# A change to a kernel

A Trainium2 kernel in raw Bass. Each change is traced through the code before it is run; then its result is given, and at the end why.

## The inputs

From the reference program:

~~~python
D_MODEL = 1024
BATCH = 1
SEQ = 512
DEPTH = 2
RMS_EPS = 1e-6
SSD_D_INNER = D_MODEL
SSD_HEAD_DIM = 64
SSD_HEADS = SSD_D_INNER // SSD_HEAD_DIM
SSD_GROUPS = 2
SSD_HEADS_PER_GROUP = SSD_HEADS // SSD_GROUPS
SSD_STATE = 128
SSD_CONV = 4
SSD_CONV_DIM = SSD_D_INNER + 2 * SSD_GROUPS * SSD_STATE
SSD_CHUNK = 128
SSD_NORM_EPS = 1e-5
RET_HEADS = 4
RET_QK_DIM = D_MODEL // 2
RET_V_DIM = D_MODEL
RET_QK_HEAD = RET_QK_DIM // RET_HEADS
RET_V_HEAD = RET_V_DIM // RET_HEADS
RET_CHUNK = 128
ROPE_BASE = 10000.0
IN_WIDTHS = (SSD_D_INNER, SSD_CONV_DIM, SSD_HEADS, RET_QK_DIM, RET_QK_DIM, RET_V_DIM, RET_V_DIM)
IN_PROJ_DIM = SSD_D_INNER + SSD_CONV_DIM + SSD_HEADS + 2 * RET_QK_DIM + 2 * RET_V_DIM
MIX_WIDTH = SSD_D_INNER + RET_V_DIM
RWKV_HEAD = 64
RWKV_HEADS = D_MODEL // RWKV_HEAD
RWKV_DECAY_LORA = 64
RWKV_A_LORA = 64
RWKV_GATE_LORA = 160
RWKV_LN_EPS = 64e-5
MOE_GROUPS = 4
MOE_EXPERTS_PER_GROUP = 4
MOE_EXPERTS = MOE_GROUPS * MOE_EXPERTS_PER_GROUP
~~~

The reference program's inputs, by name, type and shape:

~~~text
x: float32 [1, 512, 1024]
norm_mix_w: float32 [2, 1024]
norm_ffn_w: float32 [2, 1024]
norm_final_w: float32 [1024]
w_in_e: float32 [1, 1024, 5648]
ssd_conv_w: float32 [1, 4, 1536]
ssd_conv_b: float32 [1, 1536]
ssd_dt_bias: float32 [1, 16]
ssd_a_log: float32 [1, 16]
ssd_d: float32 [1, 16]
ssd_norm_w: float32 [1, 1024]
w_out_e: float32 [1, 2048, 1024]
rw_mu: float32 [1, 6, 1024]
rw_wr: float32 [1, 1024, 1024]
rw_wk: float32 [1, 1024, 1024]
rw_wv: float32 [1, 1024, 1024]
rw_wo: float32 [1, 1024, 1024]
rw_w0: float32 [1, 1024]
rw_w1: float32 [1, 1024, 64]
rw_w2: float32 [1, 64, 1024]
rw_a0: float32 [1, 1024]
rw_a1: float32 [1, 1024, 64]
rw_a2: float32 [1, 64, 1024]
rw_g1: float32 [1, 1024, 160]
rw_g2: float32 [1, 160, 1024]
rw_kk: float32 [1, 1024]
rw_ka: float32 [1, 1024]
rw_rk: float32 [1, 16, 64]
rw_lnx_w: float32 [1, 1024]
rw_lnx_b: float32 [1, 1024]
moe_wg: float32 [2, 1024, 4]
moe_bg: float32 [2, 4]
moe_we: float32 [2, 1024, 16]
moe_be: float32 [2, 16]
moe_w1: float32 [2, 16, 1024, 512]
moe_w3: float32 [2, 16, 1024, 512]
moe_w2: float32 [2, 16, 512, 1024]
~~~

## The kernel

This version passes the check below. Parts that the changes do not touch are left out, as marked.

~~~python
from contextlib import ExitStack
import concourse.bass as bass
import numpy as np
from concourse import mybir
ALU = mybir.AluOpType
ACT = mybir.ActivationFunctionType
F32 = mybir.dt.float32
I32 = mybir.dt.int32
U32 = mybir.dt.uint32
AX = mybir.AxisListType
P = 128
SEQ, D = 512, 1024
NT = SEQ // P
KD = D // P
HALF = 512
DEPTH = 2
RMS_EPS = 1e-6
S_HEADS, S_HD, S_GROUPS, S_N, S_CONV = 16, 64, 2, 128, 4
S_HPG = S_HEADS // S_GROUPS
XBC_BLOCKS = (D + 2 * S_GROUPS * S_N) // P
XPAD = SEQ + S_CONV - 1
R_HEADS, R_QK, R_V = 4, 128, 256
MOV = 4
W_HEADS, W_HD, W_LORA, G_LORA = 16, 64, 64, 160
LN_EPS = 64e-5
LOG_DECAY = -float(np.exp(-0.5))
GROUPS, EPG = 4, 4
EXPERTS, FF = GROUPS * EPG, 512
# ... lines 29 to 39 left out
TABLE = MAX_VISITS + 2
ROUTER_ROWS = 32
ROUTED = GROUPS + EXPERTS
# ... lines 43 to 48 stand in the diff
K0 = Q0 + R_HEADS * R_QK
V0 = K0 + R_HEADS * R_QK
G0 = V0 + D
# ... lines 52 to 54 left out
HK = KD // 2
# ... lines 56 to 65 left out
def shape_constants():
    i = np.arange(P)
    f = np.float32
    ident = np.eye(P)
    upto = (i[:, None] <= i[None, :])
    before = (i[:, None] < i[None, :])
    after = (i[:, None] > i[None, :])
# ... lines 73 to 83 left out
    common = np.concatenate([ident, upto, before, after, same_half, half_sel, visit, np.ones((P, P)), fold, slot_of, row_of, iota16, np.tile(head, (P, 1)), more, expert_step, row_half, -2 * visit - 1], 1).astype(f)
# ... lines 85 to 88 left out
    half = R_QK // 2
# ... lines 90 to 95 left out
C_IDENT, C_UPTO, C_BEFORE, C_AFTER, C_SAME = (P * n for n in range(5))
C_HALF = 5 * P
C_VISIT = C_HALF + 2
C_ONES = C_VISIT + TABLE
C_FOLD = C_ONES + P
C_SLOT = C_FOLD + GROUPS + EXPERTS
# ... lines 102 to 116 left out
    def __init__(self, engine, sem):
        self.engine, self.sem, self.n = engine, sem, 0
    def add(self, ins):
        ins.then_inc(self.sem, 1)
        self.n += 1
        return self.n
# ... lines 123 to 127 left out
    def wait(self, n=None):
# ... lines 129 to 132 left out
class Trunk:
    def __init__(self, nc):
        self.nc, self.phase_semaphores = nc, []
    def semaphore(self, name):
        self.phase_semaphores.append(self.nc.alloc_semaphore(name))
        return self.phase_semaphores[-1]
# ... lines 139 to 151 left out
    def load(self, sp):
        for j in range(4):
            sp.dma_start(self.room13[:, 1, 2 * j:2 * j + 2], self.w13[0, j]).then_inc(self.s_w13[j], 16)
        for j in range(2):
            sp.dma_start(self.room2[:, 1, 2 * j:2 * j + 2], self.w2[0, j]).then_inc(self.s_w2[j], 16)
class Norm:
    def __init__(self, t, tag, w_col, xn, ut, ms, banks, used=(None,) * NT, ffn=False):
        self.t, self.w_col, self.xn, self.ut, self.ms, self.banks, self.used = t, w_col, xn, ut, ms, banks, used
        self.s_ms, self.s_root, self.s_inv = (t.semaphore(f"{tag}_{n}") for n in ("ms", "root", "inverse"))
        self.s_part, self.s_copied = (t.semaphore(f"{tag}_{n}") for n in ("partial_logits", "logits_copied")) if ffn else (None, None)
        self.s_xn, self.s_tr, self.s_ev = (t.semaphore(f"{tag}_{n}") for n in ("xn", "transposed", "evacuated"))
    def mean_square(self, dve, m):
        t = self.t
        t.nc.vector.tensor_tensor_reduce(self.xn[:, m, :], t.h[:, m, :], t.h[:, m, :],
                                         1.0 / D, 0.0, ALU.mult, ALU.add, self.ms[:, m:m + 1]).then_inc(self.s_ms, 1)
    def root(self, act, m):
        act.wait_ge(self.s_ms, m + 1)
        self.t.nc.scalar.activation(self.ms[:, m:m + 1], self.ms[:, m:m + 1], ACT.Sqrt, bias=self.t.eps[:, 0:1]).then_inc(self.s_root, 1)
    def squares(self, act, m, ready, count):
        act.wait_ge(ready, count)
        self.t.nc.scalar.activation(self.xn[:, m, :], self.t.h[:, m, :], ACT.Square, accum_out=self.ms[:, m:m + 1]).then_inc(self.s_ms, 1)
    def root_of_sum(self, act, m):
        act.wait_ge(self.s_ms, m + 1)
        self.t.nc.scalar.activation(self.ms[:, m:m + 1], self.ms[:, m:m + 1], ACT.Sqrt, bias=self.t.eps[:, 0:1], scale=1.0 / D).then_inc(self.s_root, 1)
    def inverse(self, dve, m):
        dve.wait_ge(self.s_root, m + 1)
        self.t.nc.vector.reciprocal(self.ms[:, m:m + 1], self.ms[:, m:m + 1]).then_inc(self.s_inv, 1)
    def scale(self, act, m):
        act.wait_ge(self.s_inv, m + 1)
        self.t.nc.scalar.activation(self.xn[:, m, :], self.t.h[:, m, :], ACT.Copy, scale=self.ms[:, m:m + 1]).then_inc(self.s_xn, 1)
    def store(self, sp, layer):
        t = self.t
        for m in range(NT):
            sp.wait_ge(self.s_xn, m + 1)
            sp.dma_start(t.xrows[m * P:(m + 1) * P, :], self.xn[:, m, :]).then_inc(t.s_rows[layer], 16)
# ... lines 187 to 203 left out
    def scale_on_vector(self, dve, m):
        dve.wait_ge(self.s_inv, m + 1)
        self.t.nc.vector.tensor_scalar(self.xn[:, m, :], self.t.h[:, m, :], self.ms[:, m:m + 1], None, ALU.mult).then_inc(self.s_xn, 1)
# ... lines 207 to 214 left out
    def copy_parts(self, act, first, last):
        act.wait_ge(self.s_part, last)
        self.t.nc.scalar.activation(self.t.parts[:, first * P:last * P], self.t.bank[PARTS[first]][:, first * P:last * P], ACT.Copy).then_inc(self.s_copied, 1)
# ... lines 218 to 233 left out
        sem = lambda n: t.semaphore(f"combine{layer}_{n}")
        self.s_row = [sem(f"row{i}") for i in range(2 * NT)]
        self.s_mask, self.s_masked, self.s_spread, self.s_turned, self.s_kept, self.s_part, self.s_add = (
            sem(n) for n in ("mask", "masked", "spread", "turned", "kept", "last_part", "added"))
# ... lines 238 to 245 left out
        self.pos, self.n_all, self.turned, self.y, self.y2 = pos, n_all, turned, y, y2
# ... lines 247 to 250 left out
        slots = lambda blocks: wide(t.common[:, C_SLOT:C_SLOT + 32 * blocks].rearrange("p (s r) -> p s r", s=blocks).unsqueeze(1), P, NT, blocks, 32)
# ... lines 252 to 272 left out
        ch.add(nc.vector.scalar_tensor_tensor(out=self.rel[0], in0=self.gone, scalar=float(FAR), in1=self.pos[:, :, :], op0=ALU.mult, op1=ALU.add))
# ... lines 274 to 322 left out
        for half in range(2):
# ... lines 324 to 328 left out
    def __init__(self, t, c, tag, w_col, xn, ut, layer, rows, w_next):
        self.t, self.w_next = t, w_next.rearrange("(k p) n -> p k n", p=P)
        ms = c.enter_context(t.nc.sbuf_tensor(f"{tag}_ms", [P, NT], F32))
        self.norm = Norm(t, tag, w_col, xn, ut, ms, Combine.PAIRS)
        self.rows = Combine(t, layer, rows)
    def sync(self, sp):
        t = self.t
        sp.wait_ge(self.rows.s_row[2 * NT - 1], 16)
        for half in range(2):
            sp.dma_start(t.ring[half][:, :, :], self.w_next[:, :, half * HALF:(half + 1) * HALF]).then_inc(t.s_wr[half], 16)
# ... lines 339 to 353 left out
    def tensor(self, pe):
        for m in range(NT):
            self.norm.transposes(pe, m)
class FirstNorm:
# ... lines 358 to 361 left out
        ms = c.enter_context(t.nc.sbuf_tensor("mix0_ms", [P, NT], F32))
        self.norm = Norm(t, "mix0", t.col("mix0"), xn, ut, ms, [(2 * m, 2 * m + 1) for m in range(NT)])
        self.root_table = c.enter_context(t.nc.sbuf_tensor("mix0_root_table", [P, 1], F32))
        self.s_eps = t.semaphore("eps_set")
    def sync(self, sp):
# ... lines 367 to 370 left out
        for what in self.LOADS:
# ... lines 372 to 379 left out
            else:
                slot = int(what[1])
                kh, c0 = ((0, 2 * HALF), (1, 2 * HALF), (0, 0), (0, HALF))[slot]
                sp.dma_start(t.ring[slot // 2][:, slot % 2 * HK:(slot % 2 + 1) * HK, :], win[:, kh * HK:(kh + 1) * HK, X0 + c0:X0 + c0 + HALF]
                             ).then_inc(t.s_win[slot], 16)
    def scalar(self, act):
        t, a, norm = self.t, self.a, self.norm
        act.dma_start(t.common[:, :], a["common"]).then_inc(t.s_const, 16)
# ... lines 388 to 393 left out
    def vector(self, dve):
        t, norm = self.t, self.norm
        for i, eps in enumerate((RMS_EPS, 1e-5, LN_EPS)):
            t.nc.vector.memset(t.eps[:, i:i + 1], eps).then_inc(self.s_eps, 1)
        for m in range(NT):
# ... lines 399 to 409 stand in the diff
        for m in range(NT):
            self.norm.transposes(pe, m)
        pe.wait_ge(self.norm.s_ev, 2 * NT)
def in_proj_phase(t, a, xn, ut, s2, s3, s4, parts, xbc, xc, z, g, v, q, k, dt, bt, qr, kr, qt, kt, kd, tmp, a_dt, cum, ecum, ea):
    nc = t.nc
    win = a["w_in_e"][0].rearrange("(k p) n -> p k n", p=P)
    slots = [t.ring[i // 2][:, i % 2 * HK:(i % 2 + 1) * HK, :] for i in range(4)]
    early, late = slice(0, HALF // 2), slice(HALF // 2, SEQ)
    left = {"P1": ut[:, 0:HK, early], "P2": ut[:, HK:KD, early], "P3": s4, "P4": ut[:, HK:KD, late],
            "P5": ut[:, 0:HK, late], "P6": s2, "P7": s3}
    right = {"P1": "11", "P5": "12", "P3": "22", "P2": "21", "P6": "22", "P7": "11", "P4": "21"}
    steps = [("first", 0, None, 0), ("bands", 0, None, 0)] + [("x", 0, None, m) for m in range(NT)]
    for p in range(len(PAIRS)):
        for i, (prod, half) in enumerate((prod, half) for prod in PRODUCTS for half in range(2)):
# ... lines 424 to 434 left out
    made = {s: i + 1 for i, s in enumerate(s for s in steps if s[0] != "cum")}
    copied = {s: i + 1 for i, s in enumerate(s for s in steps if s[0] not in ("first", "cum") and s[2] not in ("P2", "P3", "P7"))}
    summed = {s: i + 1 for i, s in enumerate(("sum", p, c, half) for p in range(len(PAIRS)) for c in ("11", "12", "22") for half in range(2))}
    place = {0: {"11": 2, "12": 3, "22": 0, "21": 1}}
    for p in range(1, len(PAIRS)):
        old = place[p - 1]
        place[p] = {"11": old["12"], "12": old["22"], "22": old["11"], "21": old["21"]}
    loads = [0] * 4
    loaded = {("x", 0): 16, ("x", 1): 16}
# ... lines 444 to 446 left out
        for part in ("11", "12", "22", "21"):
# ... lines 448 to 460 left out
    def banks(p):
        return [(t.bank[6 * (p % 2) + half], t.bank[2 + half], t.bank[4 + half]) for half in range(2)]
    with ExitStack() as c:
        s_parts = t.semaphore("in_dt_parts")
        s_pe = t.semaphore("in_group")
        s_ev = t.semaphore("in_evacuated")
        s_add = t.semaphore("in_sums_added")
        s_left = t.semaphore("in_token_sums")
        s_t = t.semaphore("in_weight_sums")
        s_pad = t.semaphore("in_pad")
        s_dve = t.semaphore("in_dve")
        s_conv = t.semaphore("in_conv")
        s_silu = t.semaphore("in_silu")
# ... lines 474 to 480 left out
        block = c.enter_context(nc.Block())
# ... lines 482 to 484 left out
            def load(p, part):
                i, j = int(part[0]) - 1, int(part[1]) - 1
                kind, c0 = PAIRS[p][j]
                slot = place[p][part]
                sp.dma_start(slots[slot], win[:, i * HK:(i + 1) * HK, FIRST_COL[kind] + c0:FIRST_COL[kind] + c0 + HALF]).then_inc(t.s_win[slot], 16)
# ... lines 490 to 679 left out
                def landed(n):
                    pool.wait_ge(t.s_win[place[p][n]], loaded[(p, n)])
# ... lines 682 to 774 left out
    s4 = src[:, :, :].rearrange("p m (h d) -> p m h d", h=R_HEADS)
# ... lines 776 to 781 left out
        x1, x2, y1, y2 = s4[:, m, :, 0:h], s4[:, m, :, h:], d4[:, m, :, 0:h], d4[:, m, :, h:]
# ... lines 783 to 788 left out
        y1, y2 = d4[:, m, :, 0:h], d4[:, m, :, h:]
# ... lines 790 to 795 left out
        s_tr = t.semaphore("row_transposed")
        block = c.enter_context(nc.Block())
        @block.tensor
        def _(pe):
            for n, (m, b) in enumerate(todo):
                for j in range(4):
                    mm = nc.tensor.transpose(t.bank[n][:, j * P:(j + 1) * P], xc[:, 4 * b + j, m * P:(m + 1) * P], t.ident)
                mm.then_inc(s_tr, 1)
        @block.scalar
        def _(act):
            for n, (m, b) in enumerate(todo):
                if b == 0:
                    act.wait_ge(s_tr, n + 1)
                    nc.scalar.activation(xs[:, m, 0:HALF], t.bank[n][:, :], ACT.Copy)
        @block.vector
        def _(dve):
            for n, (m, b) in enumerate(todo):
                if b:
                    dve.wait_ge(s_tr, n + 1)
                    nc.vector.tensor_copy(xs[:, m, HALF:D], t.bank[n][:, :])
        @block.gpsimd
        def _(pool):
            nc.gpsimd.memset(t.zero[:, :], 0.0)
def retention_phase(t, qt, kt, kd, v, g, s, state, yraw, y, a_dt, mov):
    nc = t.nc
    gamma = [1.0 - 2.0 ** (-5.0 - h) for h in range(R_HEADS)]
    with ExitStack() as c:
# ... lines 823 to 827 left out
        s_raw = t.semaphore("ret_raw")
# ... lines 829 to 832 left out
        ss = c.enter_context(nc.sbuf_tensor("ret_ss", [P, NT, R_HEADS], F32))
        block = c.enter_context(nc.Block())
# ... lines 835 to 866 left out
            def root(act, m):
                act.wait_ge(s_ms, R_HEADS * (m + 1))
                nc.scalar.activation(ss[:, m, :], ss[:, m, :], ACT.Sqrt, bias=t.eps[:, 0:1]).then_inc(s_rt, 1)
# ... lines 870 to 898 left out
        def _(dve):
# ... lines 900 to 906 left out
            def inverse(m):
                dve.wait_ge(s_rt, m + 1)
                nc.vector.reciprocal(ss[:, m, :], ss[:, m, :]).then_inc(s_rs, 1)
            def norm(m):
                dve.wait_ge(s_rs, m + 1)
                for h in range(R_HEADS):
                    hs = slice(h * R_V, (h + 1) * R_V)
                    nc.vector.scalar_tensor_tensor(out=y[:, m, hs], in0=yraw[:, m, hs], scalar=ss[:, m, h:h + 1],
                                                   in1=g[:, m, hs], op0=ALU.mult, op1=ALU.mult)
            for m in range(NT):
# ... lines 917 to 935 left out
                if m:
                    squares(m - 1)
                if m >= 2:
                    inverse(m - 2)
            inverse(NT - 2)
# ... lines 941 to 947 stand in the diff
    nh = NT * S_HEADS
    with ExitStack() as c:
        s_seg = t.semaphore("ssd_segments")
        s_e = t.semaphore("ssd_decays")
        s_cb = t.semaphore("ssd_scores")
        s_cbm = t.semaphore("ssd_scores_masked")
# ... lines 954 to 959 left out
        s_h = t.semaphore("ssd_state")
        s_t = t.semaphore("ssd_y_read")
        s_dve = t.semaphore("ssd_dve")
        s_pool = t.semaphore("ssd_pool")
        s_skip = t.semaphore("ssd_skip")
# ... lines 965 to 975 stand in the diff
                m, gr = steps[u]
                if u >= MOV:
                    pe.wait_ge(s_mov, S_HPG * (u - MOV + 1))
                for i in range(2):
                    if u:
# ... lines 981 to 996 stand in the diff
                    pe.wait_ge(s_t, u - 1)
                for h in range(S_HPG):
                    mm = nc.tensor.matmul(t.bank[5 + u % 2][:, h * S_HD:(h + 1) * S_HD], e[:, u % 2, h, :],
                                          xdt[:, u % 2, h * S_HD:(h + 1) * S_HD], start=True, stop=True)
                if m + 1 < NT:
                    if u:
                        pe.wait_ge(s_h, u)
                    mm = nc.tensor.matmul(t.bank[7][:, :], bt[:, m, gr * P:(gr + 1) * P], xde[:, u % 2, :], start=True, stop=True)
                if m:
                    pe.wait_ge(s_h, u - 1)
# ... lines 1007 to 1012 stand in the diff
                m, gr = steps[u]
                act.wait_ge(s_gate, u + 1)
                nc.scalar.activation(y1[:, u % 2, :], y[:, m, gr * w:(gr + 1) * w], ACT.Square, accum_out=ss[:, u:u + 1]).then_inc(s_ms, 1)
            for u, (m, gr) in enumerate(steps):
                if u >= 2:
                    act.wait_ge(s_y, u - 1)
                for i in range(2):
                    act.wait_ge(s_seg, 2 * u + i + 1)
                    nc.scalar.activation(e[:, u % 2, 4 * i:4 * i + 4, :].rearrange("p h n -> p (h n)"), t.bank[i][:, :], ACT.Exp).then_inc(s_e, 1)
                if u + MOV < len(steps):
                    for h in range(S_HPG):
# ... lines 1024 to 1029 stand in the diff
                squares(act, u)
            act.wait_ge(s_ms, len(steps))
            nc.scalar.activation(ss[:, :], ss[:, :], ACT.Sqrt, bias=t.eps[:, 1:2], scale=1.0 / w).then_inc(s_rs, 1)
            act.wait_ge(s_rs, 2)
# ... lines 1034 to 1040 stand in the diff
            for u, (m, gr) in enumerate(steps):
                c0 = m * S_HEADS + gr * S_HPG
                x = xs[:, m, gr * w:(gr + 1) * w].rearrange("p (h d) -> p h d", h=S_HPG)
                xd = xdt[:, u % 2, :].rearrange("p (h d) -> p h d", h=S_HPG)
# ... lines 1045 to 1051 left out
                if 0 < m < NT - 1:
                    pool.wait_ge(s_h, u - 1)
                    nc.gpsimd.tensor_tensor(decayed[:, gr, :].rearrange("p (h d) -> p h d", h=S_HPG),
                                            state[:, gr, :].rearrange("p (h d) -> p h d", h=S_HPG),
# ... lines 1056 to 1061 stand in the diff
            def tail(u):
                m, gr = steps[u]
                c0 = m * S_HEADS + gr * S_HPG
                gs = slice(gr * w, (gr + 1) * w)
# ... lines 1066 to 1070 left out
                if m + 1 < NT:
                    if m:
                        dve.wait_ge(s_dec, u - 1)
                        nc.vector.tensor_tensor(state[:, gr, :], decayed[:, gr, :], t.bank[7][:, :], ALU.add).then_inc(s_h, 1)
                    else:
                        nc.vector.tensor_copy(state[:, gr, :], t.bank[7][:, :]).then_inc(s_h, 1)
                if m:
# ... lines 1078 to 1081 left out
                    nc.vector.tensor_tensor(yy, yy, t.bank[5 + u % 2][:, :], ALU.add).then_inc(s_t, 1)
                else:
                    nc.vector.tensor_tensor(yy, xs[:, m, gs], t.bank[5 + u % 2][:, :], ALU.add).then_inc(s_t, 1)
                dve.wait_ge(s_t, u + 1)
                nc.vector.tensor_tensor(y[:, m, gs], yy, z[:, m, gs], ALU.mult).then_inc(s_gate, 1)
            for u in range(len(steps)):
# ... lines 1088 to 1094 stand in the diff
                if u:
                    tail(u - 1)
            tail(len(steps) - 1)
            dve.wait_ge(s_rs, 1)
            nc.vector.reciprocal(ss[:, :], ss[:, :]).then_inc(s_rs, 1)
            dve.wait_ge(s_rs, 2)
# ... lines 1101 to 1193 stand in the diff
    chain.link(nc.vector.tensor_tensor(cand, x, wide(mx.unsqueeze(2), *shape), ALU.is_equal))
    chain.link(nc.vector.scalar_tensor_tensor(out=cand, in0=cand, scalar=-32.0, in1=wide(iota.unsqueeze(1), *shape),
                                              op0=ALU.mult, op1=ALU.add))
    chain.link(nc.vector.tensor_reduce(least, cand, AX.X, ALU.min))
    chain.link(nc.vector.tensor_tensor(onehot, cand, wide(least.unsqueeze(2), *shape), ALU.is_equal))
def ffn_norm(t, c, layer, banks, used):
    A = views(t, AT_FFN, [("ut", (KD, SEQ)), ("xn", (NT, D)), ("padded", (NT * ROUTED // EPG * PADDED,)), ("parts", (SEQ,))])
    t.parts = A["parts"]
    t.padded = A["padded"].rearrange("p (m g e) -> p m g e", m=NT, e=PADDED)
    return Norm(t, f"ffn{layer}", t.col(f"ffn{layer}"), A["xn"], A["ut"], t.ffn_ms, banks, used, ffn=True)
def moe(t, a, layer, first, ending):
# ... lines 1205 to 1211 left out
    A = views(t, AT_FFN, [("ut", (KD, SEQ)), ("xn", (NT, D))])
# ... lines 1213 to 1217 left out
    ut, bank = A["ut"], t.bank
# ... lines 1219 to 1221 left out
    with ExitStack() as c:
        sem = lambda n: t.semaphore(f"moe{layer}_{n}")
        s_exp, s_route, s_pick, s_prefix, s_rank = (sem(n) for n in ("exp", "route", "picked", "prefixes", "ranked"))
# ... lines 1225 to 1232 left out
        s_used, s_h, s_silu, s_u = sem("w13_used"), sem("hidden"), sem("silu"), sem("gated")
# ... lines 1234 to 1242 left out
        place = sb("place", [P, NT, lists * EPG])
# ... lines 1244 to 1249 left out
        prod, over = (sb(n, [P, NT, EXPERTS]) for n in ("prod", "over"))
# ... lines 1251 to 1273 left out
        after = ending(t, c)
        ending_rows = after.rows
        ending_rows.bind(A["ut"], pos, n_all, views(t, AT_ROWS, [("turned", (4, SEQ))])["turned"], b["y"], b["y2"])
        block = c.enter_context(nc.Block())
        halves = t.xrows.rearrange("r (h n) -> (r h) n", h=2)
        large_rows, small_rows = t.xg[0:REGION, :], t.xg[REGION:REGION + MAX_VISITS * SMALL, :]
        before, ones = t.common[:, C_BEFORE:C_BEFORE + P], t.common[:, C_ONES:C_ONES + P]
# ... lines 1281 to 1747 left out
    low, top = slice(0, W_LORA), slice(W_LORA, P)
# ... lines 1749 to 1753 left out
        sem = lambda n: t.semaphore(f"rw_{n}")
        s_w = [sem(f"weights{i}") for i in range(2)]
        s_lora, s_gate = sem("lora_loaded"), sem("gate_loaded")
        s_scaled, s_tanh = sem("mix_scaled"), sem("tanh")
        s_xj, s_pe, s_ev, s_one, s_dve = sem("mix"), sem("group"), sem("evacuated"), sem("one_minus_mu"), sem("proj_dve")
# ... lines 1759 to 1761 left out
        first = Diagonal(t, "rw", u)
        block = c.enter_context(nc.Block())
# ... lines 1764 to 1862 left out
            def evacuate(i, dst, func, rows=P, bias=0.0):
                act.wait_ge(s_pe, i + 1)
                kw = {} if func is ACT.Copy else {"bias": bias}
                nc.scalar.activation(dst, t.bank[i % BANKS][0:rows, :], func, **kw).then_inc(s_ev, 1)
# ... lines 1867 to 1980 left out
                nc.vector.scalar_tensor_tensor(out=kkn[:, b, :], in0=k[:, b, :], scalar=t.col("kk")[:, b:b + 1], in1=root,
                                               op0=ALU.mult, op1=ALU.mult).then_inc(s_inv, 1)
# ... lines 1983 to 2023 left out
    def __init__(self, t, tag, u):
        self.t, self.u = t, u
        self.s_product, self.s_evacuated = t.semaphore(f"{tag}_diagonal"), t.semaphore(f"{tag}_diagonal_evacuated")
        self.s_step, self.s_solved = t.semaphore(f"{tag}_elimination"), t.semaphore(f"{tag}_solved")
        self.turned, self.solved = (u[n].rearrange("p (c n) -> p c n", c=B32) for n in ("turned", "solved"))
# ... lines 2029 to 2040 left out
    def evacuate(self, act, banks):
        act.wait_ge(self.s_product, 1)
        for rr in range(2):
            self.t.nc.scalar.activation(self.u["diag"][:, rr * HALF:(rr + 1) * HALF], self.t.bank[banks[rr]][:, :], ACT.Copy).then_inc(self.s_evacuated, 1)
# ... lines 2045 to 2054 left out
        part = self.u["diag"][:, 0:n * w].rearrange("p (i c) -> p i c", i=n)
# ... lines 2056 to 2067 left out
            t.semaphore(f"{tag}_{n}") for n in ("norm", "centred", "squares", "var", "root", "bonus_v", "y_done"))
# ... lines 2069 to 2090 left out
    def scale(self, m):
        nc = self.t.nc
        self.dve.wait_ge(self.s_rt, self.begun(m) + 1)
        self.ch.link(nc.vector.reciprocal(self.var[:, m, :], self.var[:, m, :]))
        self.ch.link(nc.vector.tensor_tensor(self.heads(self.y[:, m, :]), self.heads(self.y[:, m, :]), self.per_head(self.var[:, m, :]), ALU.mult))
# ... lines 2096 to 2114 left out
    steps = [(m, p) for m in range(NT) for p in range(2)]
# ... lines 2116 to 2127 left out
    half = lambda rr: slice(64 * rr, 64 * rr + 64)
    quarter = lambda i: slice(B * i, B * i + B)
    with ExitStack() as c:
        sem = lambda n: t.semaphore(f"scan_{n}")
# ... lines 2132 to 2138 left out
        s_up, s_up_e, s_y, s_y_e, s_st = (sem(n) for n in ("update", "update_added", "y", "y_evacuated", "state"))
        block = c.enter_context(nc.Block())
# ... lines 2141 to 2461 left out
    LAST = NT - 1
    with ExitStack() as c:
        sem = lambda n: t.semaphore(f"out_{n}")
        s_tr, s_ev, s_pe, s_add = sem("transposed"), sem("evacuated"), sem("product"), sem("added")
        normed = HeadNorm(t, c, "out", y, v, g, lnw, lnb, sq, keep)
        norm = ffn_norm(t, c, 1, [(2 * (m % 2), 1 + 2 * (m % 2)) for m in range(NT)], (None, None, 0, 1))
        block = c.enter_context(nc.Block())
        @block.sync
        def _(sp):
            sp.wait_ge(normed.s_y, 1)
            first.load(sp)
            norm.store(sp, 1)
        @block.gpsimd
        def _(pool):
            normed.squares(pool, LAST)
# ... lines 2477 to 2516 left out
            def evacuate(m):
                for i in range(2):
                    act.wait_ge(s_tr, 2 * m + i + 1)
                    nc.scalar.activation(mt[:, 4 * i:4 * i + 4, m * P:(m + 1) * P],
                                         t.bank[2 * (m % 2) + i][:, :].rearrange("p (k n) -> p k n", k=4), ACT.Copy).then_inc(s_ev, 1)
# ... lines 2522 to 2573 left out
    low = views(t, RING, [("tt0", (D,)), ("tt1", (D,)), ("t", (HALF,)), ("inv0", (D,)), ("sa", (HALF,))])
    high = views(t, at_kkn, [("diag", (D,)), ("turned", (D,)), ("solved", (D,)), ("inv_t0", (D,))]
                 + [(f"{n}{rr}", (HALF,)) for n in ("ak", "rb", "rk") for rr in range(2)] + [("lt", (8 * 96,))])
# ... lines 2577 to 2599 left out
    def tensor(self, pe):
        pass
# ... lines 2602 to 2647 left out
AT_FFN = 32832
RING = 2 * KD * HALF
def trunk(nc, a, out):
    with ExitStack() as c:
        t = Trunk(nc)
        sb = lambda name, shape, dt=F32: c.enter_context(nc.sbuf_tensor(name, shape, dt))
# ... lines 2654 to 2664 left out
        t.arena = sb("arena", [P, ARENA])
        t.bank = [c.enter_context(nc.psum_tensor(f"bank{i}", [P, HALF], F32)) for i in range(8)]
        t.ident = t.common[:, C_IDENT:C_IDENT + P]
# ... lines 2668 to 2674 stand in the diff
        t.s_layer0 = c.enter_context(nc.semaphore("layer0_loaded"))
        t.s_wr = [c.enter_context(nc.semaphore(f"w_r_loaded{i}")) for i in range(2)]
        t.s_clear = c.enter_context(nc.semaphore("slots_cleared"))
        t.xg, t.xrows = a["xg"], a["xrows"]
        ring = views(t, 0, [("r0", (KD, HALF)), ("r1", (KD, HALF))])
        t.ring = [ring["r0"], ring["r1"]]
        at = RING
        A = views(t, at, [("ut", (KD, SEQ)), ("xbc", (XBC_BLOCKS, XPAD)), ("xc", (XBC_BLOCKS, SEQ)), ("z", (NT, D)), ("g", (NT, D)),
# ... lines 2683 to 2685 left out
        at_ut, at_xbc = at, at + KD * SEQ
# ... lines 2687 to 2694 left out
        low = views(t, at_tmp, [("s2", (HK, SEQ // 2)), ("s3", (HK, SEQ // 2))])
        s4 = t.zero[:, :].rearrange("p (k n) -> p k n", k=HK)
# ... lines 2697 to 2700 left out
        xs = views(t, at_ut, [("xs", (NT, D))])["xs"]
# ... lines 2702 to 2704 left out
        yr = views(t, at_xc, [("yr", (NT, D))])["yr"]
        yraw = views(t, 0, [("yraw", (NT, D))])["yraw"]
        S3 = views(t, at_xbc, [("mov", (MOV, S_HPG * P)), ("y1", (2, HALF)), ("cbm", (2, P))])
        retention_phase(t, qt, kt, R["kd"], A["v"], A["g"], T["s"], T2["state"], yraw, yr, A["a_dt"], S3["mov"])
# ... lines 2709 to 2722 stand in the diff
        moe(t, a, 0, first, lambda t, c: CombinedNorm(t, c, "mix1", t.col("mix1"), xn1, ut1, 0, rows0, a["rw_wr"][0]))
        first = rwkv(t, a)
        F = views(t, 0, [("y", (NT, D)), ("free", (NT, D)), ("rows", (2 * NT, D))])
        moe(t, a, 1, first, lambda t, c: CombinedFinal(t, c, a, out, t.zero, F["rows"], F["y"]))
def kernel(**inputs):
# ... lines 2728 to 2735 left out
    common, layer0 = shape_constants()
# ... lines 2737 to 2767 left out
~~~

## The check

Each version is built for the chip and then run in the instruction-level simulator with its race detector on. The run must end, and the outputs must be finite and agree with the reference within bounds. A version can fail by a data race, a semaphore race, a deadlock, NaN or inf, wrong values, a read of memory that it has not written, or a refusal by the build. The simulator fills memory that was never written with NaN and refuses most reads of bytes that still belong to an earlier tile.

## Change 1, to the kernel above

~~~diff
--- before.py
+++ after.py
@@ -43,6 +43,7 @@
 PADDED = 3 * EPG - 2
 PARTS, LOGITS = (5, 5, 5, 6), 4
 AT_W13 = 0
+AT_W2_FREE = AT_W13 + 2 * KD * 2 * FF + 2 * FF // P * D - D
 Z0, X0 = 0, D
 DT0 = X0 + XBC_BLOCKS * P
 Q0 = DT0 + S_HEADS
@@ -399,11 +400,11 @@
             dve.wait_ge(t.s_x[m], 16)
             norm.mean_square(dve, m)
             norm.inverse(dve, m)
-            if m == 1:
+            if m == 2:
                 dve.wait_ge(t.s_const, 2 * 16)
-            if m:
-                norm.evacuate(dve, m - 1)
-        norm.evacuate(dve, NT - 1)
+                norm.evacuate(dve, 0)
+        for m in range(1, NT):
+            norm.evacuate(dve, m)
         dve.wait_ge(norm.s_ev, 2 * NT)
     def tensor(self, pe):
         pe.wait_ge(self.t.s_const, 2 * 16)
@@ -941,7 +942,196 @@
             squares(NT - 1)
             inverse(NT - 1)
             norm(NT - 1)
-def ssd_phase(t, xc, xs, bt, z, dt, a_dt, mov, ecum, e, xdt, xde, state, decayed, y1, cbm, y, next_weights):
+class OutProjection:
+    ORDER = [("P1", 0), ("P1", 1), ("P5", 0), ("P5", 1), ("P3", 0), ("P3", 1), ("P2", 0), ("P2", 1), ("P6", 0), ("P6", 1), ("P7", 0), ("P7", 1),
+             ("P4", 0), ("P4", 1)]
+    LAST = ORDER[:10] + [("P7", 0), ("P4", 0), ("P7", 1), ("P4", 1)]
+    SOURCES = 2
+    TURNED = (6, 7)
+    GOES_TO = {"P1": "11", "P5": "22", "P3": "12", "P2": "11", "P6": "12", "P7": "22", "P4": "21"}
+    def __init__(self, t, c, a, y, yr, mt, early_sums, late_sums, first):
+        self.t, self.y, self.yr, self.mt, self.first = t, y, yr, mt, first
+        self.w = a["w_out_e"][0].rearrange("(j k p) n -> j p k n", p=P, k=KD)
+        sem = lambda n: t.semaphore(f"wout_{n}")
+        self.s_yr, self.s_yr_ev, self.s_scaled, self.s_tr, self.s_ev = sem("yr_turned"), sem("yr_kept"), sem("ssd_scaled"), sem("turned"), sem("kept")
+        self.s_pe, self.s_add, self.s_t, self.s_left = sem("product"), sem("added"), sem("weight_sums"), sem("token_sums")
+        self.norm = ffn_norm(t, c, 0, [(2 * (m % 2), 2 * (m % 2) + 1) for m in range(NT)], (None, None, 0, 1))
+        self.slots = [t.ring[i // 2][:, i % 2 * HK:(i % 2 + 1) * HK, :] for i in range(4)]
+        self.made = {(p, prod, half): i + 1 for i, (p, prod, half) in enumerate(
+            (p, prod, half) for p in range(self.SOURCES) for prod, half in (self.ORDER if p == 0 else self.LAST))}
+        self.added = self.made
+        self.place = {0: {"11": 0, "12": 1, "22": 2, "21": 3}}
+        old = self.place[0]
+        self.place[1] = {"11": old["12"], "12": old["22"], "22": old["11"], "21": old["21"]}
+        loads, self.loaded = [0] * 4, {}
+        for p in range(self.SOURCES):
+            for part in ("11", "12", "22", "21"):
+                loads[self.place[p][part]] += 16
+                self.loaded[(p, part)] = loads[self.place[p][part]]
+        early, late = slice(0, HALF // 2), slice(HALF // 2, SEQ)
+        self.left = []
+        for p, (s2, s3, s4) in enumerate((early_sums, late_sums)):
+            low, high = (mt[:, (1 - p) * KD + i * HK:(1 - p) * KD + (i + 1) * HK, :] for i in range(2))
+            self.left.append({"P1": low[:, :, early], "P2": high[:, :, early], "P3": s4, "P4": high[:, :, late], "P5": low[:, :, late], "P6": s2, "P7": s3})
+        self.right = {"P1": "11", "P5": "12", "P3": "22", "P2": "21", "P6": "22", "P7": "11", "P4": "21"}
+    def load(self, sp, p, part):
+        i, j = int(part[0]) - 1, int(part[1]) - 1
+        slot = self.place[p][part]
+        sp.dma_start(self.slots[slot], self.w[1 - p][:, i * HK:(i + 1) * HK, j * HALF:(j + 1) * HALF]).then_inc(self.t.s_wout[slot], 16)
+    def sync(self, sp):
+        for part in ("11", "12", "22", "21"):
+            self.load(sp, 0, part)
+        sp.wait_ge(self.s_pe, self.made[(0, "P5", 1)])
+        sp.wait_ge(self.s_t, 2)
+        self.load(sp, 1, "11")
+        sp.wait_ge(self.s_pe, self.made[(0, "P6", 1)])
+        sp.wait_ge(self.s_t, 4)
+        self.load(sp, 1, "12")
+        sp.wait_ge(self.s_pe, self.made[(0, "P7", 1)])
+        self.load(sp, 1, "22")
+        sp.wait_ge(self.s_pe, self.made[(0, "P4", 1)])
+        self.load(sp, 1, "21")
+        self.first.load(sp)
+        self.norm.store(sp, 0)
+    def turn_retention(self, pe, k):
+        t = self.t
+        if k:
+            pe.wait_ge(self.s_yr_ev, k)
+        for m in range(NT):
+            mm = t.nc.tensor.transpose(t.bank[4][:, m * P:(m + 1) * P], self.yr[:, m, k * P:(k + 1) * P], t.ident)
+        mm.then_inc(self.s_yr, 1)
+    def keep_retention(self, act, k):
+        act.wait_ge(self.s_yr, k + 1)
+        self.t.nc.scalar.activation(self.mt[:, KD + k, :], self.t.bank[4][:, :], ACT.Copy).then_inc(self.s_yr_ev, 1)
+    def banks(self, p, half):
+        return self.t.bank[6 * p + half], self.t.bank[2 + half], self.t.bank[4 + half]
+    def product(self, pe, p, prod, half):
+        t, nc = self.t, self.t.nc
+        a_bank, c_bank, b_bank = self.banks(p, half)
+        bank = {"P5": c_bank, "P3": c_bank, "P2": b_bank}.get(prod, a_bank)
+        begins = prod in ("P1", "P5", "P2")
+        part = self.right[prod]
+        if prod in ("P1", "P3", "P2"):
+            pe.wait_ge(t.s_wout[self.place[p][part]], self.loaded[(p, part)])
+        if prod in ("P5", "P6", "P7", "P4"):
+            pe.wait_ge(self.s_t, 4 * p + {"P5": 1, "P6": 2, "P7": 3, "P4": 4}[prod])
+        if prod in ("P5", "P3"):
+            pe.wait_ge(self.s_left, 4 * p + (2 if prod == "P5" else 4))
+        if p and prod in ("P5", "P2"):
+            pe.wait_ge(self.s_add, self.added[(0, "P3" if prod == "P5" else "P2", half)])
+        if p and prod == "P1":
+            pe.wait_ge(self.s_ev, KD)
+        if prod in ("P3", "P6", "P7", "P4"):
+            pe.wait_ge(self.s_add, self.added[(p, {"P3": "P5", "P6": "P1", "P7": "P6", "P4": "P7"}[prod], half)])
+        u, w = self.left[p][prod], self.slots[self.place[p][part]]
+        for kk in range(HK):
+            mm = nc.tensor.matmul(bank[:, :], u[:, kk, half * P:(half + 1) * P], w[:, kk, :],
+                                  start=begins and kk == 0, stop=kk == HK - 1, skip_group_check=not begins)
+        mm.then_inc(self.s_pe, 1)
+    def tensor(self, pe):
+        t, norm = self.t, self.norm
+        pe.wait_ge(self.s_yr_ev, KD)
+        for i, (prod, half) in enumerate(self.ORDER):
+            self.product(pe, 0, prod, half)
+            if 4 <= i < 4 + KD:
+                n = i - 4
+                if n == 0:
+                    pe.wait_ge(self.s_scaled, NT * S_GROUPS)
+                if n >= 2:
+                    pe.wait_ge(self.s_ev, n - 1)
+                for m in range(NT):
+                    mm = t.nc.tensor.transpose(t.bank[self.TURNED[n % 2]][:, m * P:(m + 1) * P], self.y[:, m, n * P:(n + 1) * P], t.ident)
+                mm.then_inc(self.s_tr, 1)
+        for prod, half in self.LAST:
+            self.product(pe, 1, prod, half)
+            if (prod, half) == ("P7", 0):
+                norm.transposes(pe, 0)
+            if (prod, half) == ("P7", 1):
+                pe.wait_ge(self.s_add, self.added[(1, "P3", 1)])
+                norm.transposes(pe, 1)
+                norm.transposes(pe, 2)
+        norm.partial_logits(pe, 0, 0)
+        norm.partial_logits(pe, 0, 1)
+        norm.unscaled_transposes(pe, NT - 1, self.s_add, len(self.added))
+        norm.partial_logits(pe, 0, 2)
+        norm.partial_logits(pe, 0, 3)
+        norm.fold_logits(pe, 0, NT - 1, 1)
+        norm.fold_logits(pe, NT - 1, NT, 2)
+    def scalar(self, act):
+        t, norm = self.t, self.norm
+        for n in range(KD):
+            act.wait_ge(self.s_tr, n + 1)
+            t.nc.scalar.activation(self.mt[:, n, :], t.bank[self.TURNED[n % 2]][:, :], ACT.Copy, scale=t.col("ssdn")[:, n:n + 1]).then_inc(self.s_ev, 1)
+        for m in range(NT - 1):
+            norm.root(act, m)
+            norm.scale(act, m)
+        norm.squares(act, NT - 1, self.s_add, len(self.added))
+        norm.root_of_sum(act, NT - 1)
+        norm.copy_parts(act, 0, NT - 1)
+        norm.copy_parts(act, NT - 1, NT)
+    def token_sums(self, engine, owner, p):
+        left = self.left[p]
+        early_low, early_high, late_low, late_high = left["P1"], left["P2"], left["P5"], left["P4"]
+        owner.tensor_tensor(left["P7"], early_low, late_low, ALU.subtract).then_inc(self.s_left, 1)
+        engine.wait_ge(self.s_left, 4 * p + 1)
+        owner.tensor_tensor(late_low, late_low, late_high, ALU.add).then_inc(self.s_left, 1)
+        engine.wait_ge(self.s_left, 4 * p + 2)
+        owner.tensor_tensor(left["P6"], late_low, early_low, ALU.subtract).then_inc(self.s_left, 1)
+        engine.wait_ge(self.s_left, 4 * p + 3)
+        owner.tensor_tensor(left["P3"], early_high, left["P6"], ALU.subtract).then_inc(self.s_left, 1)
+    def gpsimd(self, pool):
+        t, nc = self.t, self.t.nc
+        for p in range(self.SOURCES):
+            part = {n: self.slots[slot] for n, slot in self.place[p].items()}
+            def landed(n):
+                pool.wait_ge(t.s_wout[self.place[p][n]], self.loaded[(p, n)])
+            landed("11")
+            landed("12")
+            nc.gpsimd.tensor_tensor(part["12"], part["12"], part["11"], ALU.subtract).then_inc(self.s_t, 1)
+            if p == 0:
+                pool.wait_ge(self.s_yr_ev, KD)
+                self.token_sums(pool, nc.gpsimd, 0)
+            landed("22")
+            pool.wait_ge(self.s_t, 4 * p + 1)
+            pool.wait_ge(self.s_pe, self.made[(p, "P3", 1)])
+            nc.gpsimd.tensor_tensor(part["22"], part["22"], part["12"], ALU.subtract).then_inc(self.s_t, 1)
+            pool.wait_ge(self.s_t, 4 * p + 2)
+            pool.wait_ge(self.s_pe, self.made[(p, "P1", 1)])
+            nc.gpsimd.tensor_tensor(part["11"], part["22"], part["11"], ALU.subtract).then_inc(self.s_t, 1)
+            landed("21")
+            pool.wait_ge(self.s_pe, self.made[(p, "P2", 1)])
+            nc.gpsimd.tensor_tensor(part["21"], part["21"], part["22"], ALU.subtract).then_inc(self.s_t, 1)
+    def add(self, dve, p, prod, half):
+        a_bank, c_bank, b_bank = self.banks(p, half)
+        bank = {"P5": c_bank, "P3": c_bank, "P2": b_bank}.get(prod, a_bank)
+        i, j = (int(n) - 1 for n in self.GOES_TO[prod])
+        dve.wait_ge(self.s_pe, self.made[(p, prod, half)])
+        part = self.t.h[:, 2 * i + half, j * HALF:(j + 1) * HALF]
+        self.t.nc.vector.tensor_tensor(part, part, bank[:, :], ALU.add).then_inc(self.s_add, 1)
+    def vector(self, dve):
+        t, norm = self.t, self.norm
+        def squares(m, last):
+            dve.wait_ge(self.s_add, self.added[last])
+            norm.mean_square(dve, m)
+        for prod, half in self.ORDER:
+            self.add(dve, 0, prod, half)
+        dve.wait_ge(self.s_ev, KD)
+        self.token_sums(dve, t.nc.vector, 1)
+        t.nc.vector.memset(t.padded, -3e38)
+        for prod, half in self.LAST:
+            self.add(dve, 1, prod, half)
+            if prod == "P6":
+                squares(half, (1, "P6", half))
+                norm.inverse(dve, half)
+            if (prod, half) == ("P4", 0):
+                squares(2, (1, "P4", 0))
+                norm.inverse(dve, 2)
+                norm.evacuate(dve, 0)
+        for m in range(1, NT):
+            norm.evacuate(dve, m)
+        norm.inverse(dve, NT - 1)
+        norm.scale_on_vector(dve, NT - 1)
+def ssd_phase(t, xc, xs, bt, z, dt, a_dt, mov, ecum, e, xdt, xde, state, decayed, y1, cbm, y, ending):
     nc = t.nc
     steps = [(m, gr) for m in range(NT) for gr in range(S_GROUPS)]
     w = S_HPG * S_HD
@@ -965,11 +1155,11 @@
         s_ms = t.semaphore("ssd_ms")
         s_rs = t.semaphore("ssd_rs")
         ss = c.enter_context(nc.sbuf_tensor("ssd_ss", [P, len(steps)], F32))
+        out = ending(t, c)
         block = c.enter_context(nc.Block())
         @block.sync
         def _(sp):
-            for n in range(2):
-                sp.dma_start(t.ring[n], next_weights[n]).then_inc(t.s_wout[n], 16)
+            out.sync(sp)
         @block.tensor
         def _(pe):
             def front(u):
@@ -981,16 +1171,17 @@
                         pe.wait_ge(s_e, 2 * (u - 1) + i + 1)
                     nc.tensor.matmul(t.bank[i][:, :], t.common[:, C_AFTER:C_AFTER + P], mov[:, u % MOV, i * HALF:(i + 1) * HALF],
                                      start=True, stop=True).then_inc(s_seg, 1)
-                if u >= 2:
-                    pe.wait_ge(s_cbm, u - 1)
+                if u:
+                    pe.wait_ge(s_cbm, u)
                 ms = slice(m * P, (m + 1) * P)
-                nc.tensor.matmul(t.bank[2 + 2 * (u % 2)][:, 0:P], xc[:, KD + gr, ms], xc[:, KD + S_GROUPS + gr, ms],
+                nc.tensor.matmul(t.bank[2][:, 0:P], xc[:, KD + gr, ms], xc[:, KD + S_GROUPS + gr, ms],
                                  start=True, stop=True).then_inc(s_cb, 1)
             front(0)
             for u, (m, gr) in enumerate(steps):
                 ms = slice(m * P, (m + 1) * P)
                 if u + 1 < len(steps):
                     front(u + 1)
+                out.turn_retention(pe, u)
                 pe.wait_ge(s_m, u + 1)
                 pe.wait_ge(s_x, u + 1)
                 if u >= 2:
@@ -1007,6 +1198,10 @@
                     pe.wait_ge(s_t, u)
                     mm = nc.tensor.matmul(t.bank[3][:, :], xc[:, KD + S_GROUPS + gr, ms], state[:, gr, :], start=True, stop=True)
                 mm.then_inc(s_y, 1)
+            pe.wait_ge(s_cbm, len(steps))
+            pe.wait_ge(s_t, len(steps))
+            pe.wait_ge(s_h, len(steps) - S_GROUPS)
+            out.tensor(pe)
         @block.scalar
         def _(act):
             def squares(act, u):
@@ -1024,6 +1219,7 @@
                         col = (u + MOV) * S_HPG + h
                         nc.scalar.activation(mov[:, u % MOV, h * P:(h + 1) * P], t.common[:, C_UPTO:C_UPTO + P], ACT.Copy,
                                              scale=a_dt[:, col:col + 1]).then_inc(s_mov, 1)
+                out.keep_retention(act, u)
                 if u >= 2:
                     squares(act, u - 2)
             for u in range(len(steps) - 2, len(steps)):
@@ -1034,7 +1230,8 @@
             for u, (m, gr) in enumerate(steps):
                 if u % 2:
                     gs = slice(gr * w, (gr + 1) * w)
-                    nc.scalar.activation(y[:, m, gs], y[:, m, gs], ACT.Copy, scale=ss[:, u:u + 1])
+                    nc.scalar.activation(y[:, m, gs], y[:, m, gs], ACT.Copy, scale=ss[:, u:u + 1]).then_inc(out.s_scaled, 1)
+            out.scalar(act)
         @block.gpsimd
         def _(pool):
             ch = Chain(pool, s_pool)
@@ -1056,6 +1253,8 @@
                                             wide(ecum[:, nh + c0:nh + c0 + S_HPG].unsqueeze(2), P, S_HPG, S_HD), ALU.mult).then_inc(s_dec, 1)
                 nc.gpsimd.tensor_tensor(x, x, wide(t.row("dskip")[:, gr * S_HPG:(gr + 1) * S_HPG].unsqueeze(2), P, S_HPG, S_HD),
                                         ALU.mult).then_inc(s_skip, 1)
+            pool.wait_ge(s_seg, 2 * len(steps))
+            out.gpsimd(pool)
         @block.vector
         def _(dve):
             ch = Chain(dve, s_dve)
@@ -1088,7 +1287,7 @@
                 dve.wait_ge(s_cb, u + 1)
                 if u >= 2:
                     dve.wait_ge(s_m, u - 1)
-                nc.vector.tensor_tensor(cbm[:, u % 2, :], t.bank[2 + 2 * (u % 2)][:, 0:P], t.common[:, C_UPTO:C_UPTO + P], ALU.mult).then_inc(s_cbm, 1)
+                nc.vector.tensor_tensor(cbm[:, u % 2, :], t.bank[2][:, 0:P], t.common[:, C_UPTO:C_UPTO + P], ALU.mult).then_inc(s_cbm, 1)
                 dve.wait_ge(s_cbm, u + 1)
                 dve.wait_ge(s_e, 2 * (u + 1))
                 nc.vector.tensor_tensor(e[:, u % 2], e[:, u % 2], wide(cbm[:, u % 2, :].unsqueeze(1), P, S_HPG, P), ALU.mult).then_inc(s_m, 1)
@@ -1101,93 +1300,8 @@
             for u, (m, gr) in enumerate(steps):
                 if u % 2 == 0:
                     gs = slice(gr * w, (gr + 1) * w)
-                    nc.vector.tensor_scalar(y[:, m, gs], y[:, m, gs], ss[:, u:u + 1], None, ALU.mult)
-def proj_phase(t, tag, srcs, scales, mt, chunks, ring, w_sem, ffn_layer, first):
-    nc = t.nc
-    n_half = len(srcs)
-    with ExitStack() as c:
-        s_tr = t.semaphore(f"{tag}_transposed")
-        s_ev = t.semaphore(f"{tag}_evacuated")
-        s_pe = t.semaphore(f"{tag}_group")
-        s_add = t.semaphore(f"{tag}_added")
-        s_use = t.semaphore(f"{tag}_chunk_used")
-        norm = ffn_norm(t, c, ffn_layer, [(2 * (m % 2), 2 * (m % 2) + 1) for m in range(NT)], (None, None, 0, 1))
-        block = c.enter_context(nc.Block())
-        banks = n_half * KD
-        @block.sync
-        def _(sp):
-            for n in range(2, len(chunks)):
-                half, part = divmod(n - 2, n_half)
-                if part == n_half - 1:
-                    sp.wait_ge(s_pe, NT * (half + 1))
-                else:
-                    sp.wait_ge(s_use, half + 1)
-                sp.dma_start(ring[n % 2], chunks[n]).then_inc(w_sem[n % 2], 16)
-            sp.wait_ge(s_pe, 2 * NT - 1)
-            first.load(sp)
-            norm.store(sp, ffn_layer)
-        @block.tensor
-        def _(pe):
-            for n in range(banks):
-                if n >= 8:
-                    pe.wait_ge(s_ev, n - 7)
-                for m in range(NT):
-                    mm = nc.tensor.transpose(t.bank[n % 8][:, m * P:(m + 1) * P], srcs[n // KD][:, m, (n % KD) * P:(n % KD + 1) * P], t.ident)
-                mm.then_inc(s_tr, 1)
-            pe.wait_ge(s_ev, banks)
-            for n in range(len(chunks)):
-                half, part = divmod(n, n_half)
-                pe.wait_ge(w_sem[n % 2], 16 * (n // 2 + 1))
-                for m in range(NT):
-                    for kk in range(KD):
-                        mm = nc.tensor.matmul(t.bank[4 * half + m][:, :], mt[:, part * KD + kk, m * P:(m + 1) * P],
-                                              ring[n % 2][:, kk, :], start=part == 0 and kk == 0,
-                                              stop=part == n_half - 1 and kk == KD - 1)
-                    if part == n_half - 1:
-                        mm.then_inc(s_pe, 1)
-                    elif m == NT - 1:
-                        mm.then_inc(s_use, 1)
-                    if n == len(chunks) - 1 and m:
-                        norm.transposes(pe, m - 1)
-            norm.partial_logits(pe, ffn_layer, 0)
-            norm.partial_logits(pe, ffn_layer, 1)
-            norm.unscaled_transposes(pe, NT - 1, s_add, 2 * NT)
-            norm.partial_logits(pe, ffn_layer, 2)
-            norm.partial_logits(pe, ffn_layer, 3)
-            norm.fold_logits(pe, 0, NT - 1, 1)
-            norm.fold_logits(pe, NT - 1, NT, 2)
-        @block.scalar
-        def _(act):
-            for n in range(0, banks):
-                act.wait_ge(s_tr, n + 1)
-                sc = scales[n // KD]
-                nc.scalar.activation(mt[:, n, :], t.bank[n % 8][:, :], ACT.Copy,
-                                     scale=1.0 if sc is None else sc[:, n % KD:n % KD + 1]).then_inc(s_ev, 1)
-            for m in range(NT - 1):
-                norm.root(act, m)
-                norm.scale(act, m)
-            norm.squares(act, NT - 1, s_add, 2 * NT)
-            norm.root_of_sum(act, NT - 1)
-            norm.copy_parts(act, 0, NT - 1)
-            norm.copy_parts(act, NT - 1, NT)
-        @block.vector
-        def _(dve):
-            nc.vector.memset(t.padded, -3e38)
-            for half in range(2):
-                for m in range(NT):
-                    dve.wait_ge(s_pe, NT * half + m + 1)
-                    hs = t.h[:, m, half * HALF:(half + 1) * HALF]
-                    nc.vector.tensor_tensor(hs, hs, t.bank[4 * half + m][:, :], ALU.add).then_inc(s_add, 1)
-                    if half and m < NT - 1:
-                        dve.wait_ge(s_add, NT + m + 1)
-                        norm.mean_square(dve, m)
-                        norm.inverse(dve, m)
-                        if m:
-                            norm.evacuate(dve, m - 1)
-            for m in range(NT - 2, NT):
-                norm.evacuate(dve, m)
-            norm.inverse(dve, NT - 1)
-            norm.scale_on_vector(dve, NT - 1)
+                    nc.vector.tensor_scalar(y[:, m, gs], y[:, m, gs], ss[:, u:u + 1], None, ALU.mult).then_inc(out.s_scaled, 1)
+            out.vector(dve)
 def first_max(nc, chain, onehot, x, mx, least, cand, iota):
     shape = [P, NT, x.shape[2]]
     chain.link(nc.vector.tensor_reduce(mx, x, AX.X, ALU.max))
@@ -2668,7 +2782,7 @@
         t.col = lambda n: t.cols[:, COLS[n][0]:COLS[n][0] + COLS[n][1]]
         t.row = lambda n: t.rows[:, ROWS[n][0]:ROWS[n][0] + ROWS[n][1]]
         t.s_win = [c.enter_context(nc.semaphore(f"w_in_loaded{i}")) for i in range(4)]
-        t.s_wout = [c.enter_context(nc.semaphore(f"w_out_loaded{i}")) for i in range(2)]
+        t.s_wout = [c.enter_context(nc.semaphore(f"w_out_loaded{i}")) for i in range(4)]
         t.s_rows = [c.enter_context(nc.semaphore(f"rows_stored{i}")) for i in range(DEPTH)]
         t.s_x = [c.enter_context(nc.semaphore(f"x_loaded{m}")) for m in range(NT)]
         t.s_const, t.s_more = c.enter_context(nc.semaphore("constants_loaded")), c.enter_context(nc.semaphore("more_constants_loaded"))
@@ -2709,14 +2823,16 @@
         S1 = views(t, at_q, [("e", (2, S_HPG, P)), ("xdt", (2, HALF)), ("xde", (2, HALF))])
         S2 = views(t, at_tmp, [("state", (S_GROUPS, HALF)), ("decayed", (S_GROUPS, HALF))])
         ys = A["v"]
-        w = a["w_out_e"][0].rearrange("(j k p) n -> j p k n", p=P, k=KD)
-        w_out = [w[j][:, :, n * HALF:(n + 1) * HALF] for n in range(2) for j in range(2)]
-        ssd_phase(t, A["xc"], xs, A["bt"], A["z"], A["dt"], A["a_dt"], S3["mov"], A["ecum"], S1["e"], S1["xdt"], S1["xde"],
-                  S2["state"], S2["decayed"], S3["y1"], S3["cbm"], ys, w_out)
         mt = views(t, at_z, [("mt", (2 * KD, SEQ))])["mt"]
+        token = (HK, SEQ // 2)
+        O1 = views(t, at_xbc, [("s2", token), ("s3", token), ("s4", token)])
+        O2 = views(t, AT_FFN + 2 * KD * SEQ + NT * ROUTED // EPG * PADDED + SEQ, [("s2", token), ("s3", token)])
+        O3 = views(t, AT_W2_FREE, [("s4", token)])
         t.recycle_semaphores()
         first = FirstExpert(t, a, 0)
-        proj_phase(t, "wout", [ys, yr], [t.col("ssdn"), None], mt, w_out, t.ring, t.s_wout, 0, first)
+        out_projection = lambda t, c: OutProjection(t, c, a, ys, yr, mt, (O1["s2"], O1["s3"], O1["s4"]), (O2["s2"], O2["s3"], O3["s4"]), first)
+        ssd_phase(t, A["xc"], xs, A["bt"], A["z"], A["dt"], A["a_dt"], S3["mov"], A["ecum"], S1["e"], S1["xdt"], S1["xde"],
+                  S2["state"], S2["decayed"], S3["y1"], S3["cbm"], ys, out_projection)
         xn1 = views(t, RING + 7 * KD * SEQ, [("xn", (NT, D))])["xn"]
         ut1 = views(t, RING, [("ut", (KD, SEQ))])["ut"]
         rows0 = views(t, RING, [("rows", (2 * NT, D))])["rows"]
~~~

### Trace

1. The diff hunk by hunk.
   - Constants: `AT_W2_FREE` becomes an arena offset.
   - `FirstNorm.vector`: `evacuate` moves later.
   - `proj_phase` is replaced by `OutProjection`, a seven-product scheme over four ring slots. Its banks are 0-5, then 6, 7 and 2-5, with turns in 6 and 7. Among its semaphores are `s_pe`, `s_add`, `s_t`, `s_left` and `s_wout[0..3]`.
   - `ssd_phase`, sync and tensor: the weight loads go to `out.sync`, the scores use bank 2 only, and retention is turned through bank 4.
   - `ssd_phase`, scalar, pool and vector: each tail calls `out.*`, and `s_scaled` is added.
   - `trunk`: four `s_wout`; `mt`, O1, O2 and O3 views; an earlier `recycle_semaphores`.

2. `FirstNorm`. Each m has its own banks (2m, 2m+1), so the transposes never wait on an evacuation. DVE does `mean_square` and `inverse` for m=0, 1, 2, then `evacuate(0)`, then m=3, then `evacuate(1..3)`. The constants wait still precedes the first evacuation, and no cycle arises.

3. Scores in bank 2. `front(u)` waits `s_cbm >= u`, and DVE raises that count when it has read the previous scores. Front(1) waits 1, from DVE's u=0 work, which needs only front(0). Front(7) waits 7. The single bank is protected.

4. Does bank 4 cycle? `turn_retention(k)` waits `s_yr_ev >= k` and runs after front(k+1). Front(k+1) waits `s_e` of Exp(k), which ScalarE does before `keep_retention(k)`. At k=0 there is no wait; at k=4 it waits 4; at k=7 it waits 7. ScalarE's `s_y >= u-1` at u concerns step u-2, already issued by PE. There is no deadlock.

5. Banks at the hand-over. PE waits `s_cbm` 8, `s_t` 8, `s_h` 6 and `s_yr_ev` 8. That covers bank 2, banks 3, 5 and 6, bank 7, and bank 4. Banks 0 and 1 were read by Exp, and PE's `s_m` wait covers that, since DVE waits `s_e` before raising `s_m`.

6. The algebra. Rows are tokens 0-255 and 256-511, and columns are HALF each. Pool makes T1=B12-B11, T2=B22-T1, T3=T2-B11_old=B22-B12, T4=B21-T2. The token sums are S3=A11-A21, S1=A21+A22, S2=S1-A11, S4=A12-S2.
   The output 11 gets P1+P2. Output 12 gets P5+P3 and P1+P6. Output 22 gets P5 and P1+P6+P7. Output 21 adds P4 to the last. With B22-B12 in T3 the signs agree with the scheme. The `h` index `2 * i + half` matches the 128-token blocks.

7. Ring slots. Source 1 "11" goes to slot 1 (T1 of source 0) after P5 and `s_t` 2. "12" goes to slot 2 (T2) after P6 and `s_t` 4. "22" goes to slot 0 (T3) after P7, and "21" to slot 3 after P4. Each slot totals 16 then 32 in `loaded`, so the reuse is closed by those waits.

8. Arena offsets in fp32 words. RING = 2*8*512 = 8192. `ut` is 8192-12288. `xbc` is 12*515 = 6180, to 18468. `xc` is 12*512 = 6144, to 24612. `z` runs to 28708 and `g` to 32804. `mt` at `at_z` is 8192 long, 24612-32804, below AT_FFN = 32832. The retention half of `mt` covers `g`, which is dead; the SSD half covers `z` and is written only after `s_scaled` reaches 8. O1 is 12288-15360, over `mov`; Pool enters `out.gpsimd` after `s_seg` 16, the last read of `mov`. These are all ordered.

9. O3. `AT_W2_FREE` = 0 + 16384 + 2*512//128*1024 (8192) - 1024 = 23552. Its `s4` is 4*256 = 1024 words, 23552-24576. It is the left operand of P3 for source 1. Who else touches those words? `FirstExpert.load` writes `room13[:, 1, ...]` (four pieces of two rows) and `room2[:, 1, 2 * j:2 * j + 2]` for j=0, 1.
   The constant's own form says `room13` is 2 x 8 x 1024 words from AT_W13, 0-16384, and `room2` is 2 x 4 x 1024 from 16384. Slot 1 of `room2` is then 20480-24576, and j=1 covers rows 2 and 3, 22528-24576. Row 3 is 23552-24576, exactly `s4`. The lines that build the two rooms are left out; the offsets rest on that formula and on the sizes of the loads. The end, 24576, also sits just below `mt` at 24612, as a load that ran while `mt` was in use would need.

10. Is that load ordered against `s4`? In `OutProjection.sync`: `sp.wait_ge(self.s_pe, self.made[(0, "P4", 1)])`, value 14, then `self.load(sp, 1, "21")`, then `self.first.load(sp)`. No further wait stands between.
    DVE writes `s4` in `token_sums(dve, t.nc.vector, 1)`, after its add for (0, P4, 1), which itself waits `s_pe >= 14`. Its fourth instruction writes `left["P3"]`. So the DMA and the DVE write start from the same event, with nothing between them. PE reads `s4` in products (1, P3, 0) and (1, P3, 1), numbers 19 and 20 on `s_pe`; the DMA waits for 14 only. The completion semaphore `s_w2[1]` is not waited by either.
    The Trainium skill's DMA page makes the completion semaphore the only ordering an author has here, and this DMA's is unused by DVE and PE. Whichever lands last, the DMA write and the DVE write, and the DMA write and the PE read, are unordered.

11. O1 against the same load: `room13` slot 1 covers 8192-16384, which holds O1. Its readers P3, P6 and P7 of source 0 precede P4 on PE, and `s_pe >= 14` closes that. By contrast, against this load the late `s4` has no such guard.

12. O2: 32832 + 8192 + 200 + 512 = 41736 onward, 2048 words, outside the weight rooms and past the norm's `parts`. Arena size is left out.

13. Adds into `h`. P3's add of half 0 (`s_add` 5) and P6's add of half 0 (9) both update output 12. P6 in source 0 waits only `s_add` for P1, so DVE's program order alone separates them by three adds. The Trainium skill's VectorE page warns that same-engine read-after-write is not safe in itself, though it names an intervening op as enough in what it measured. This is a lesser doubt.

14. Norm tail. Transposes(0) uses banks 0 and 1; P3 of source 1 already waited `s_add` past 14. Transposes(1) waits the P3 add for banks 2 and 3. DVE evacuates 0 before its P7 add, so transposes(2) is fed. No cycle is evident there.

15. Weighing: the unguarded expert load over the late `s4` is present on every schedule, and a race detector would meet it before the wrong product shows in an output. The `h` adds are second. The forecast is a data race; the remaining doubt is the unprinted room layout.

Verdict before the run: it fails with a data race (chance of passing: 14 in 100).

### Result

The version failed with a data race.

~~~text
RaceCondition: Single-core race (core 0)
READ(h) without proper synchronization with prior op WRITE(h) which is DVE instruction #285, but this READ is only synchronized with DVE instructions through #284.
Prior Instruction I-2557 : DVE TensorTensor wait:S[wout_product]>=5 out=[dt.float32@h_set+512:[[4096, 128], [1, 512]]] in=[dt.float32@h_set+512:[[4096, 128], [1, 512]], dt.float32@bank2_set:[[512, 128], [1, 512]]] op=AluOpType.add  update:S[wout_added]++1
Current Instruction I-2565 : DVE TensorTensor wait:S[wout_product]>=9 out=[dt.float32@h_set+512:[[4096, 128], [1, 512]]] in=[dt.float32@h_set+512:[[4096, 128], [1, 512]], dt.float32@bank0_set:[[512, 128], [1, 512]]] op=AluOpType.add  update:S[wout_added]++1
~~~

## Trying a fix

Step 13 found it: add 9, (0, P6, 0), reads `h` after add 5, (0, P3, 0), synchronized only through add 4. `add` must wait for P3's count. Step 10's `s4` likely races too; `first.load` must wait for (1, P3, 1), whatever the room layout.

~~~diff
--- before.py
+++ after.py
@@ -992,4 +992,5 @@
         sp.wait_ge(self.s_pe, self.made[(0, "P4", 1)])
         self.load(sp, 1, "21")
+        sp.wait_ge(self.s_pe, self.made[(1, "P3", 1)])
         self.first.load(sp)
         self.norm.store(sp, 0)
@@ -1107,4 +1108,6 @@
         i, j = (int(n) - 1 for n in self.GOES_TO[prod])
         dve.wait_ge(self.s_pe, self.made[(p, prod, half)])
+        if prod == "P6":
+            dve.wait_ge(self.s_add, self.added[(p, "P3", half)])
         part = self.t.h[:, 2 * i + half, j * HALF:(j + 1) * HALF]
         self.t.nc.vector.tensor_tensor(part, part, bank[:, :], ALU.add).then_inc(self.s_add, 1)
~~~

P6 now waits for add 5 or 6, and for 19 or 20 with source 1; the other repeated outputs are covered by PE's `s_add` waits. The expert load waits for `s_pe` 20, after PE's last read of `s4`. Each wait looks back to work that does not need its own waiter, so no cycle arises. A second fault in arena lines left out remains the main risk. Chance of passing: 77 in 100.

The patched version passed the check.

The run confirms that the patch cures the reported race with a real ordering, though not on a chip, where it was not run. It does not prove the `first.load` hunk, which no run tested alone and which rests in part on left-out room lines. The try's "whatever the room layout" goes too far: if the rooms do not overlap `s4`, that wait is not needed. That hunk gives up the expert load's overlap with source 1's first products, through (1, P3, 1).

## Why change 1 failed

Issue order on DVE is not completion: by the VectorE page of the Trainium skill, a same-engine read-after-write needs more than the DRAIN. A wait on PE's product proves only the adds that PE had itself waited for. The old `proj_phase` added to each `hs` slice once, so no such pair existed.

On a chip, three adds stand between the two, and the VectorE page measured one intervening DVE op as removing the stale read. So the reported pair is likely only the checker's objection (not run).

The trace in hindsight. The verdict reached the outcome by another cause: step 10's DMA race decided the forecast, while the reported pair stood in step 13 as "a lesser doubt". Step 15's "The `h` adds are second" is false: the adds fail at product 9, before the load's wait for 14. Step 14's "DVE evacuates 0 before its P7 add" is false for half 0: `evacuate(0)` follows adds (P7, 0) and (P4, 0), and of the two P7 adds it precedes only (P7, 1).

Step 9 rested on left-out room lines. The failing run stopped before it could test that race, and the patched version orders the load after the last read of `s4`, so its pass does not show whether the two overlap.

To carry over. When a change turns one accumulation per slice into several read-modify-writes by the same VectorE queue, check for each pair which wait or explicit drain proves the earlier add complete; of those adds, a wait on another engine's product proves only the ones that engine had waited for.
